# A change to a kernel

A Trainium2 kernel in Tile. Each change is traced through the code before it is run; then its result is given, and at the end why.

## The inputs

From the reference program:

~~~python
D_MODEL = 1024
BATCH = 1
SEQ = 2048
DEPTH = 1
GRID_W = 64
MEM_TOKENS = 256
MLSTM_HEADS = 4
MLSTM_QK_DIM = 64
MLSTM_V_DIM = 128
MLSTM_CHUNK = 64
MLSTM_CONV = 5
NA_HEADS = 8
NA_HEAD_DIM = 32
NA_WIN_ROWS = 8
NA_WIN_COLS = 16
MEM_HEADS = 4
MEM_HEAD_DIM = 64
N_BRANCH = 3
D_FF = 4 * D_MODEL
EPS = 1e-6
MLSTM_QK_W = MLSTM_HEADS * MLSTM_QK_DIM
MLSTM_V_W = MLSTM_HEADS * MLSTM_V_DIM
NA_W = NA_HEADS * NA_HEAD_DIM
MEM_W = MEM_HEADS * MEM_HEAD_DIM
IN_SPLITS = (2 * MLSTM_QK_W, MLSTM_V_W, MLSTM_V_W, 2 * MLSTM_HEADS, 2 * MLSTM_HEADS,
             3 * NA_W, MEM_W, N_BRANCH * D_MODEL)
D_IN = sum(IN_SPLITS)
kernel_name = 'hybrid_mlstm_natten_memxattn_block'
_drawn_inputs = setup_inputs
def setup_inputs(seed: int = 0) -> dict:
    key = jax.random.key(seed)
    ks = jax.random.split(key, 24)
    nrm = lambda k, shape, scale: jax.random.normal(k, shape, jnp.float32) * scale
    gain = lambda k, shape: 1.0 + 0.1 * jax.random.normal(k, shape, jnp.float32)
    L = DEPTH
    f_bias = (jnp.linspace(3.0, 6.0, MLSTM_HEADS, dtype=jnp.float32)[None, None, :]
              + nrm(ks[8], (L, 2, MLSTM_HEADS), 0.1))
    return {
        'x': nrm(ks[0], (BATCH, SEQ, D_MODEL), 1.0),
        'mem': nrm(ks[1], (BATCH, MEM_TOKENS, D_MODEL), 1.0),
        'g_mix': gain(ks[2], (L, D_MODEL)),
        'w_in': nrm(ks[3], (L, D_MODEL, D_IN), D_MODEL ** -0.5),
        'conv_w': nrm(ks[4], (L, MLSTM_CONV, 2 * MLSTM_QK_W), MLSTM_CONV ** -0.5),
        'conv_b': nrm(ks[5], (L, 2 * MLSTM_QK_W), 0.02),
        'b_igate': nrm(ks[6], (L, 2, MLSTM_HEADS), 0.1),
        'b_fgate': f_bias,
        'g_mlstm': gain(ks[7], (L, MLSTM_V_W)),
        'w_proj_mlstm': nrm(ks[9], (L, MLSTM_V_W, D_MODEL), MLSTM_V_W ** -0.5),
        'g_na_q': gain(ks[10], (L, NA_HEAD_DIM)),
        'g_na_k': gain(ks[11], (L, NA_HEAD_DIM)),
        'rpb': nrm(ks[12], (L, NA_HEADS, 2 * NA_WIN_ROWS - 1, 2 * NA_WIN_COLS - 1), 0.1),
        'w_proj_na': nrm(ks[13], (L, NA_W, D_MODEL), NA_W ** -0.5),
        'g_mem': gain(ks[14], (L, D_MODEL)),
        'w_mem_kv': nrm(ks[15], (L, D_MODEL, 2 * MEM_W), D_MODEL ** -0.5),
        'g_mem_q': gain(ks[16], (L, MEM_HEAD_DIM)),
        'g_mem_k': gain(ks[17], (L, MEM_HEAD_DIM)),
        'w_proj_mem': nrm(ks[18], (L, MEM_W, D_MODEL), MEM_W ** -0.5),
        'w_out': nrm(ks[19], (L, D_MODEL, D_MODEL), D_MODEL ** -0.5),
        'g_ffn': gain(ks[20], (L, D_MODEL)),
        'w_up': nrm(ks[21], (L, D_MODEL, D_FF), D_MODEL ** -0.5),
        'w_down': nrm(ks[22], (L, D_FF, D_MODEL), D_FF ** -0.5),
    }
def setup_inputs(seed=0):
    import zlib
    import numpy as np
    out = dict(_drawn_inputs(seed))
    spreads = {}
    factors = {'conv_b': 32.004,
     'b_igate': 64.0,
     'g_na_q': 6.629,
     'g_na_k': 6.582,
     'rpb': 28.737,
     'g_mem': 6.754,
     'g_mem_q': 8.0,
     'g_mem_k': 8.0,
     'g_mlstm': 7.255}
    for name, (base, spread) in spreads.items():
        noise = np.random.default_rng([zlib.crc32(name.encode()), seed]).standard_normal(out[name].shape)
        drawn = base * np.exp(spread * noise) if base else spread * noise
        out[name] = __import__('jax').numpy.asarray(drawn.astype(out[name].dtype))
    for name, factor in factors.items():
        out[name] = (out[name] * factor).astype(out[name].dtype)
    return out
~~~

## The kernel

This version passes the check below. Parts that the changes do not touch are left out, as marked.

~~~python
import numpy as np
import concourse.bass as bass
from concourse import mybir
F32 = mybir.dt.float32
F32R = mybir.dt.float32r
BF16 = mybir.dt.bfloat16
AF = mybir.ActivationFunctionType
ALU = mybir.AluOpType
AX = mybir.AxisListType
PSUM = bass.MemoryType.PSUM
DRAM = bass.MemoryType.DRAM
D = 1024
S = 2048
TB = 512
LOW = 200
LATER = 60
TICKS_2, START_2 = 4, 20
EV = {1: 2, 2: 2, 3: 9}
XT = 2
MEM_T, MEM_R = 6, 3
POOL_W = 4
LATER_3 = 6
STORE = 'sync'
ORDER_0 = (2, 3, 0, 1)
WSP, WRAW, AHEAD = 5, 3, 5
NB = S // TB
EPS = 1e-6
NEG = -1e30
FF = 4096
ROWS, GW = 32, 64
GATES_1 = [2, 3]
GATES_2 = [1, 0]
SPILL = [0, 1]
NA_RATE = {0: 1, 1: 1, 2: 1, 3: 2}
def units(g):
    def navm(w):
        return [(np.concatenate([w[q:q + 256, 2064:2576], w[q:q + 256, 1536:1552]], axis=1)
                 .reshape(2, 128, 528).transpose(1, 0, 2), 2) for q in range(0, 1024, 256)]
    def ch(w):
        return [(w[:, c:c + 128].reshape(8, 128, 128).transpose(1, 0, 2), 8) for c in range(0, w.shape[1], 128)]
    def tok(w):
        return [(w[q:q + 256, c:c + 512].reshape(2, 128, 512).transpose(1, 0, 2), 2)
                for c in range(0, w.shape[1], 512) for q in range(0, w.shape[0], 256)]
    win = g["w_in"]
    mlp = []
    for c in range(0, FF, 512):
        mlp += ch(g["w_up"][:, c:c + 512]) + tok(g["w_down"][c:c + 512])
    return dict(w_mem_kv=tok(g["w_mem_kv"]), naqk=tok(win[:, 1552:2064]), qk=ch(win[:, 0:512]),
                v=tok(win[:, 512:1024]),
                gate=ch(win[:, 2576:5648]), o=tok(win[:, 1024:1536]),
                proj=ch(np.concatenate([g["w_proj_mlstm"], g["w_proj_na"], g["w_proj_mem"]])),
                w_out=tok(g["w_out"]), mlp=mlp, navm=navm(win))
def unit_index():
    shapes = dict(w_in=(D, 5648), w_mem_kv=(D, 512), w_proj_mlstm=(512, D), w_proj_na=(256, D),
                  w_proj_mem=(256, D), w_out=(D, D), w_up=(D, FF), w_down=(FF, D))
    out, n = {}, 0
    for name, us in units({k: np.zeros(v, np.int8) for k, v in shapes.items()}).items():
        out[name] = [(n + i, nk) for i, (_, nk) in enumerate(us)]
        n += len(us)
    return out
class Body:
    def __init__(self, tc, a):
        self.tc, self.nc, self.a = tc, tc.nc, a
        self.n = self.nw = 0
        self.later = LATER
        self.streams, self.qkq, self.memq, self.aux_end = [], [], [], False
        self.na_ready, self.na_end, self.na_rate, self.tk = [], False, 1, 0
        self.jobs = []
        self.wplan, self.wready = self.plan(), []
    def t(self, tag, shape, bufs, dt=F32):
        self.n += 1
        return self.p_a.tile(list(shape), dt, name=f"{tag}_{self.n}", tag=tag, bufs=bufs)
    def ev(self):
        return self.t("ev", [128, 512], self.ev_bufs)
    def store(self, dst, src):
        getattr(self.nc, STORE).dma_start(dst, src)
    def ps(self, tag, shape=(128, 512)):
        self.n += 1
        return self.p_ps.tile(list(shape), F32, name=f"{tag}_{self.n}", tag=tag, padded_shape=[128, 512] if len(shape) == 2 else None)
    def tick(self):
        f = self.jobs.pop(0) if self.jobs else None
        if f:
            f()
        for g in list(self.streams):
            try:
                next(g)
            except StopIteration:
                self.streams.remove(g)
        self.tk = (self.tk + 1) % 4
    def drain(self):
        while self.streams:
            self.tick()
    def unit_stream(self, q, lanes):
        live = [None] * len(lanes)
        while q or any(live) or not self.aux_end:
            for i, ticks in enumerate(lanes):
                if self.tk not in ticks:
                    continue
                while live[i] or q:
                    live[i] = live[i] or q.pop(0)
                    try:
                        next(live[i])
                        break
                    except StopIteration:
                        live[i] = None
            yield
    def plan(self):
        u = unit_index()
        out = list(u["w_mem_kv"])
        for b in range(NB):
            for n in ("naqk", "qk", "navm", "v"):
                out += u[n]
            if b in GATES_1:
                out += u["gate"]
            out += u["o"]
        for g in GATES_2:
            out += u["gate"]
        return out + (2 * (u["proj"] + u["w_out"]) + u["mlp"]) * (NB // 2)
    def fetch(self):
# ... lines 120 to 122 left out
        raw = self.p_w.tile([128, 1056], F32, name=f"wr_{self.n}", tag="wraw", bufs=WRAW)
        w = self.p_w.tile([128, 2, 1056], F32R, name=f"ws_{self.n}", tag="wsp", bufs=WSP)
# ... lines 125 to 129 left out
        self.tc.cur_priority = prio + self.later
        nc.scalar.activation(w[:, 0], raw, AF.Copy)
        self.nw += 1
        eng = nc.gpsimd if self.nw % POOL_W == 0 else nc.vector
# ... lines 134 to 136 left out
    def take(self, n=4):
        while len(self.wready) < n + AHEAD and self.wplan:
            self.fetch()
        w, self.wready = self.wready[:n], self.wready[n:]
        return w
    def mm3(self, out, lhs, rhs, first, last):
        mm = self.nc.tensor.matmul
        mm(out, lhs[0], rhs[0], start=first, stop=False)
        mm(out, lhs[0], rhs[1], start=False, stop=False)
        mm(out, lhs[1], rhs[0], start=False, stop=last)
    def run(self):
        tc = self.tc
        with tc.tile_pool(name="c", bufs=1) as self.p_c, \
             tc.tile_pool(name="dr", bufs=1, space=DRAM) as self.p_d, \
             tc.tile_pool(name="w", bufs=1) as self.p_w:
            with tc.manual_schedule(engines={mybir.EngineType.PE}):
                self.phases()
    def psum(self, fn, **bufs):
        with self.tc.tile_pool(name="ps" + fn.__name__, bufs=1, space=PSUM) as pool:
            self.p_ps = PsPool(pool, bufs)
            fn()
    def phases(self):
        tc = self.tc
        self.consts()
        self.scratch()
        with tc.tile_pool(name="h", bufs=1) as self.p_h:
            with tc.tile_pool(name="x", bufs=1) as self.p_x, \
                 tc.tile_pool(name="p1", bufs=1) as self.p_a:
                self.ev_bufs = EV[1]
                self.psum(self.phase_1, mm=2, tr=3, mx=3)
            with tc.tile_pool(name="p2", bufs=1) as self.p_a:
                self.ev_bufs = EV[2]
                self.psum(self.phase_2, mm=2, pn=2, mx=4)
            with tc.tile_pool(name="p3", bufs=1) as self.p_a:
                self.ev_bufs = EV[3]
                self.psum(self.phase_3, mm=5, tr=3)
        self.debug()
    def debug(self):
        for k, ap in self.a.items():
            if k.startswith("dbg_"):
                src = self.scr[k[4:]]
                if isinstance(src, list):
                    for i, s in enumerate(src):
                        self.nc.sync.dma_start(ap[i], s)
                else:
                    self.nc.sync.dma_start(ap, src)
    def consts(self):
        nc, a = self.nc, self.a
        ct = lambda name, shape, dt=F32: self.p_c.tile(shape, dt, name=name)
        self.ident = ct("ident", [128, 128])
        nc.vector.memset(self.ident, 0.0)
        nc.gpsimd.affine_select(out=self.ident, in_=self.ident, compare_op=ALU.not_equal, fill=1.0,
                                base=0, pattern=[[-1, 128]], channel_multiplier=1)
        self.mhalf = ct("mhalf", [128, 16])
        nc.vector.memset(self.mhalf, -0.5)
        self.gbc = ct("gbc", [128, D])
    def scratch(self):
        d = lambda name, shape, dt=F32: self.p_d.tile(shape, dt, name=name)
        self.scr = dict(
            qk=d("s_qk", [128, 4, S]),
            v=[d(f"s_v{b}", [TB, 512]) for b in range(NB)],
            og=[d(f"s_o{b}", [TB, 512]) for b in range(NB)],
            gate=[d(f"s_g{b}", [24, 128, TB]) for b in range(NB)],
            qs=d("s_qs", [128, 8, 2, 2, 2, 128]),
            ks=d("s_ks", [128, 2, 2, S]),
            vna=d("s_vna", [2, ROWS, 40, 256]),
            hf=[d(f"s_hf{c}", [128, 512]) for c in range(S // 128)],
            hna=d("s_hna", [128, 2, 2, S]),
            hmem=d("s_hmem", [128, 2, 2, S]),
            ig=d("s_ig", [8, S]),
            fg=d("s_fg", [8, S]),
            lf=d("s_lf", [8, S]),
            w=[[d(f"s_w{i}{b}", [4, TB]) for b in range(NB)] for i in range(2)],
            hm=[d(f"s_hm{b}", [128, 2, 4, TB]) for b in range(NB)],
            hT={b: d(f"s_hT{b}", [128, 2, 8, TB]) for b in SPILL},
        )
    def rstd(self, ss, n, tag):
        nc = self.nc
        k = ss.shape[1]
        self.n += 1
        r = self.p_c.tile([128, k], F32, name=f"rs_{self.n}", tag="rs" + tag, bufs=4)
        nc.gpsimd.tensor_scalar(r, ss, 1.0 / n, EPS, ALU.mult, ALU.add)
        nc.gpsimd.tensor_tensor(r, r, self.mhalf[:, :k], ALU.pow)
        return r
    def small(self, k, tag):
        self.n += 1
        return self.p_c.tile([128, k], F32, name=f"sm_{self.n}", tag=f"sm{tag}{k}", bufs=12)
    def prep(self, xt, gbc, out, junk):
        nc = self.nc
        ss = self.small(1, "x")
        nc.scalar.activation(junk, xt, AF.Square, accum_out=ss)
        r = self.rstd(ss, D, "x")
        nc.vector.scalar_tensor_tensor(out, xt, r, gbc, ALU.mult, ALU.mult)
    def trans_part(self, xh, dst, t, g):
        nc = self.nc
        p = self.ps("tr", (128, 4, 128))
        for j in range(4):
            nc.tensor.transpose(p[:, j], xh[:, j * 128:(j + 1) * 128], self.ident)
        hi = dst[:, 0, 4 * g:4 * g + 4, t * 128:(t + 1) * 128]
        lo = dst[:, 1, 4 * g:4 * g + 4, t * 128:(t + 1) * 128]
        nc.scalar.activation(hi, p, AF.Copy)
        nc.vector.tensor_tensor(lo, p, hi.bitcast(F32), ALU.subtract)
    def trans(self, xh, dst, t, later=0):
        jobs = [lambda g=g: self.trans_part(xh[:, g * 512:g * 512 + 512], dst, t, g) for g in range(2)]
        if later:
            self.jobs += [None] * (later - len(self.jobs) - 1) + jobs
        else:
            for f in jobs:
                f()
    def load_norm(self, src, gbc, gsrc=None, xt=None):
        self.n += 1
        if xt is None:
            xt = self.p_x.tile([128, D], F32, name=f"xt_{self.n}", tag="xt", bufs=XT)
        self.nc.sync.dma_start(xt, src)
        if gsrc:
            self.nc.sync.dma_start(gbc, gsrc)
        junk = self.p_x.tile([128, D], BF16, name=f"xq_{self.n}", tag="xq", bufs=1)
        self.prep(xt, gbc, xt, junk)
        return xt
    def phase_1(self):
        nc, a = self.nc, self.a
        p_a = self.p_a
        nc.scalar.activation(p_a.tile([128, 16], F32, name="warm"), self.mhalf, AF.Exp)
        self.xorder = [(0, t) for t in ORDER_0] + [(b, t) for b in range(1, NB) for t in range(4)]
        self.xhs = []
        self.hT = self.p_h.tile([128, 2, 8, TB], F32R, name="hT", tag="hT", bufs=1)
        self.streams = [self.unit_stream(self.qkq, [(1,)]), self.unit_stream(self.memq, [(0, 2)]), self.na_stream()]
        self.mem_setup()
        self.bif = p_a.tile([16, 1], F32, name="bif")
        nc.sync.dma_start(self.bif, a["b_if"])
        cw = p_a.tile([128, 4, 6], F32, name="cw")
        nc.sync.dma_start(cw, a["conv_wb"])
        self.cw = p_a.tile([128, 4, 6], F32, name="cws")
        nc.vector.tensor_scalar(self.cw[:, 0:2], cw[:, 0:2], 1.0 / 16, None, ALU.mult)
        nc.vector.tensor_scalar(self.cw[:, 2:4], cw[:, 2:4], 0.5, None, ALU.mult)
        self.halo = p_a.tile([128, 4, 4], F32, name="halo")
        nc.vector.memset(self.halo, 0.0)
        gna = p_a.tile([128, 2], F32, name="gna_raw")
        nc.sync.dma_start(gna, a["g_na"])
        self.gna = p_a.tile([128, 2], F32, name="gna")
        nc.vector.tensor_scalar(self.gna[:, 0:1], gna[:, 0:1], 32 ** -0.5, None, ALU.mult)
        nc.vector.tensor_copy(self.gna[:, 1:2], gna[:, 1:2])
        for b in range(NB):
            self.na_rate = NA_RATE[b]
            self.block_a(b)
        self.aux_end = self.na_end = True
        self.drain()
    def prep_x(self, gsrc=None, xt=None):
        if self.xorder:
            b, t = self.xorder.pop(0)
            r0 = b * TB + t * 128
            self.xhs.append((self.load_norm(self.a["x"][r0:r0 + 128], self.gbc, gsrc, xt), t))
    def trans_x(self, later=1):
        if self.xhs:
            xh, t = self.xhs.pop(0)
            self.trans(xh, self.hT, t, later)
    def lhs_tok(self, hT, k, t):
        sl = slice(t * 128, (t + 1) * 128)
        return hT[:, 0, k, sl], hT[:, 1, k, sl]
    def tok_group(self, lhsT, w, t, cols=slice(0, 512), every=2):
        p = self.ps("mm")[:, :cols.stop - cols.start]
        for k in range(8):
            wk = w[k // 2]
            self.mm3(p, self.lhs_tok(lhsT, k, t), (wk[:, 0, k % 2, cols], wk[:, 1, k % 2, cols]), k == 0, k == 7)
            if k % every == every - 1:
                self.tick()
        return p
    def ch_group(self, w, rhs, ks=range(8)):
        p = self.ps("mm")
        for k in ks:
            self.mm3(p, (w[:, 0, k], w[:, 1, k]), (rhs[:, 0, k], rhs[:, 1, k]), k == ks[0], k == ks[-1])
            if k % 2:
                self.tick()
        return p
    def block_a(self, b):
# ... lines 312 to 314 left out
        for i, t in enumerate(ORDER_0 if b == 0 else range(4)):
            if i == 0 or b == 0 and i < 3:
                self.trans_x()
            if b and i == 0 or b == 0 and i == 3:
                self.prep_x()
            if b == 0 and i == MEM_R:
                self.mem_rms()
            p = self.tok_group(hT, w, t)
            z = self.t("zna", [128, 512], 3)
            nc.scalar.activation(z, p, AF.Copy)
            self.qkq.append(self.na_qk(b, t, z.rearrange("p (a b) -> p a b", b=32)))
        if b in SPILL:
            for k in range(8):
                self.jobs += [lambda k=k: self.store(self.scr["hT"][b][:, :, k], hT[:, :, k].bitcast(F32)), None]
        for c in range(4):
            self.conv(b, c, self.ch_group(self.take(1)[0], hT))
        w = self.take(4)
        zif = self.t("zif", [128, 4, 16], 1)
        for t in range(4):
            p = self.tok_group(hT, w, t, slice(0, 256), 4)
            s = self.ev()[:, 0:256]
            nc.scalar.activation(s, p, AF.Copy)
            for half in range(2):
                for r in range(2):
                    p0 = r * 64 + half * 24
                    self.store(self.scr["vna"][half, 8 * b + 2 * t + r], s[p0:p0 + 40])
            p = self.tok_group(hT, w, t, slice(256, 528), 4)
            z = self.t("zm", [128, 256], 4)
            nc.vector.tensor_copy(z, p[:, 0:256])
            nc.scalar.activation(zif[:, t], p[:, 256:272], AF.Copy)
            self.memq.append(self.mem_unit(b, t, z))
        for g in {0: [0], 1: [1, 2], 2: [3, 4], 3: [5, 6, 7]}[b]:
# ... lines 347 to 349 left out
        for t in range(4):
            p = self.tok_group(hT, w, t)
            s = self.ev()
            nc.scalar.activation(s, p, AF.Copy)
            self.store(self.scr["v"][b][t * 128:(t + 1) * 128], s)
        if b in GATES_1:
            for j in range(24):
                self.gate(b, j)
        w = self.take(4)
        for t in range(4):
# ... lines 360 to 363 left out
            s = self.ev()
            nc.scalar.activation(s, p, AF.Tanh, scale=0.5)
            self.store(self.scr["og"][b][t * 128:(t + 1) * 128], s)
            if b == NB - 1:
                ts = slice(t * 128, (t + 1) * 128)
                src = self.scr["hT"][GATES_2[0]]
                if t < 3:
# ... lines 371 to 375 left out
    def if_rows(self, b, zif):
        nc = self.nc
        p = self.ps("tr", (128, 4, 128))
        for t in range(4):
            nc.tensor.transpose(p[0:16, t], zif[:, t], self.ident)
        s = self.ev()
        nc.scalar.activation(s[0:16], p[0:16].rearrange("p a b -> p (a b)"), AF.Identity, bias=self.bif)
        for j, name in enumerate(("ig", "fg")):
            self.store(self.scr[name][:, b * TB:(b + 1) * TB], s[8 * j:8 * j + 8])
    def gate(self, b, j):
        p = self.ch_group(self.take(1)[0], self.hT)
        s = self.ev()
        self.nc.scalar.activation(s, p, AF.Tanh, scale=0.5)
        self.store(self.scr["gate"][b][j], s)
    def late_gates(self, more):
        while self.gq and more():
            b, j = self.gq.pop(0)
            if j == 0 and b != GATES_2[0]:
                for k in range(0, 8, 2):
                    self.nc.sync.dma_start(self.hT[:, :, k:k + 2].bitcast(F32), self.scr["hT"][b][:, :, k:k + 2])
                for _ in range(TICKS_2):
                    self.tick()
            self.gate(b, j)
    def phase_2(self):
        nc, a = self.nc, self.a
        self.ml_consts()
        self.ml_logsig()
        self.streams = [self.ml_stream()]
        self.gq = [(b, j) for b in GATES_2 for j in range(24)]
        self.late_gates(lambda: self.streams)
        self.drain()
    def ml_stream(self):
        for _ in range(START_2):
            yield
        dirs = [list(range(16)), list(range(15, -1, -1))]
        live = [[], []]
        when = {0: [(2, 0)], 1: [(1, 1), (2, 1), (0, 1)], 2: [(3, 0), (1, 2)], 3: [(1, 3)]}
        d = 0
        while any(dirs) or any(live[0]) or any(live[1]):
            c = dirs[d].pop(0) if dirs[d] else None
            if c is not None and c % 4 == (0, 3)[d]:
                self.ml_block(d, c // 4)
            live[d] = [None if c is None else self.ml_chunk(d, c)] + live[d][:3]
            for tick in range(4):
                for age, _ in when[tick]:
                    if age < len(live[d]) and live[d][age]:
                        next(live[d][age], None)
                yield
            if len(live[d]) == 4:
                live[d][3] = None
            d = 1 - d
    def conv(self, b, c, p):
        nc = self.nc
        last = b == NB - 1
        n = TB + 2 if last else TB
        self.n += 1
        z = self.p_a.tile([128, TB + 6], F32, name=f"cz_{self.n}", tag="cz", bufs=2)
        nc.vector.tensor_copy(z[:, 0:4], self.halo[:, c])
        nc.scalar.activation(z[:, 4:4 + TB], p, AF.Copy)
        if last:
            nc.vector.memset(z[:, 4 + TB:], 0.0)
# ... lines 437 to 440 left out
        y = self.p_a.tile([128, TB + 2], F32, name=f"cy_{self.n}", tag="cy", bufs=2)[:, :n]
# ... lines 442 to 444 left out
        th = self.p_a.tile([128, TB + 2], F32, name=f"ct_{self.n}", tag="cy", bufs=2)[:, :n]
        nc.scalar.activation(th, y, AF.Tanh, scale=8.0 if c < 2 else 1.0)
        nc.vector.scalar_tensor_tensor(y, th, 1.0, y, ALU.add, ALU.mult)
        j0 = 2 if b == 0 else 0
        t0 = b * TB - 2
        self.store(self.scr["qk"][:, c, t0 + j0:t0 + n], y[:, j0:n])
        self.tc.cur_priority -= LOW
    def ml_consts(self):
        nc, p = self.nc, self.p_a
        t = lambda name, shape, dt=F32: p.tile(shape, dt, name=name)
# ... lines 455 to 482 left out
    def row(self, tag, shape, bufs=2):
        self.n += 1
        return self.p_a.tile(list(shape), F32, name=f"{tag}_{self.n}", tag=tag, bufs=bufs)
    def quarters(self):
        x = self.ev()
        return [x[:, i * 128:i * 128 + 128] for i in range(4)]
    def ml_logsig(self):
# ... lines 490 to 493 left out
        nc.scalar.activation(e, f, AF.Abs)
        nc.scalar.activation(e, e, AF.Exp, scale=-1.0)
        nc.vector.tensor_scalar(u, e, 1.0, None, ALU.add)
        nc.scalar.activation(l, u, AF.Ln)
        nc.vector.scalar_tensor_tensor(u, u, -1.0, e, ALU.add, ALU.subtract)
        nc.scalar.activation(e, l, AF.Exp, scale=-1.0)
        nc.vector.tensor_tensor(u, u, e, ALU.mult)
        nc.vector.tensor_tensor(l, l, u, ALU.subtract)
        nc.vector.scalar_tensor_tensor(l, f, 0.0, l, ALU.min, ALU.subtract)
        self.store(view(self.scr["lf"]), l)
    def ml_block(self, d, b):
        nc = self.nc
        n = b if d == 0 else 3 - b
        hs = slice(32 * d, 32 * d + 4)
        if d == 0:
            self.packs.append({x: self.row("r_" + x, (36, TB + (x == "m")), bufs=1) for x in "ifbmw"})
        P = {x: y[hs] for x, y in self.packs[n].items()}
        ig, lf, bs, m, w = (P[x] for x in "ifbmw")
# ... lines 512 to 519 left out
        nc.vector.tensor_copy(carry, m[:, TB:] if d == 0 else m[:, 0:1])
        lo = slice(32 - 32 * d, 36 - 32 * d)
        at, rp = self.at[d, n % 2], self.rp[d, n % 2]
        a, r = ig, bs
        nc.vector.tensor_tensor(a, ig, bs, ALU.subtract)
        nc.scalar.activation(at[hs], a, AF.Copy)
        nc.vector.tensor_tensor(at[lo], a, at[hs].bitcast(F32), ALU.subtract)
        nc.vector.tensor_tensor(r, bs, cm, ALU.subtract)
        nc.scalar.activation(rp[hs].bitcast(F32R), r, AF.Copy)
        nc.vector.tensor_tensor(rp[lo], r, rp[hs], ALU.subtract)
        ms = (m[:, 0:TB] if d == 0 else m[:, 1:]).rearrange("p (c t) -> p c t", t=128)
        ms = ms[:, :, 0:1] if d == 0 else ms[:, :, 127:128]
        nc.vector.tensor_tensor(w.rearrange("p (c t) -> p c t", t=128), r.rearrange("p (c t) -> p c t", t=128),
                                ms.to_broadcast([4, 4, 128]), ALU.add)
        nc.scalar.activation(w, w, AF.Exp)
        self.store(self.scr["w"][d][b], w)
        p = self.ps("mx", (128, 4, 128))
        for c in range(4):
            nc.tensor.transpose(p[:, c, 0:4], cm[:, c * 128:(c + 1) * 128], self.ident[hs, hs])
        em = self.row(f"r_em{d}", (128, 4, 4))
        nc.scalar.activation(em, p[:, :, 0:4], AF.Exp, scale=-1.0)
        self.rows[d, b] = dict(at=at, rp=rp, em=em)
    def ml_chunk(self, d, c):
        nc = self.nc
        b, cc = c // 4, c % 4
        cs = slice(cc * 128, cc * 128 + 128)
        first = c == (0 if d == 0 else 15)
        final = c == (15 if d == 0 else 0)
        tl = 127 if d == 0 else 0
        R = self.rows[d, b]
        qk = self.t(f"qk{d}", [128, 4, 128], 2)
        nc.sync.dma_start(qk, self.scr["qk"][:, :, c * 128:(c + 1) * 128])
        v1 = self.t(f"v1{d}", [128, 4, 129], 2)
        nc.gpsimd.memset(v1[:, :, 128:129], 1.0)
        nc.sync.dma_start(v1[:, :, 0:128], self.scr["v"][b][cs].rearrange("t (h e) -> t h e", h=4))
        rd = self.rd[d, c % 2]
        if not first:
            wb = self.row(f"wb{d}", (128, 2, 128), bufs=4)
            for i in range(2):
                nc.sync.dma_start(wb[i * 64:i * 64 + 64], self.scr["w"][d][b][i::2, cs].unsqueeze(0).to_broadcast([64, 2, 128]))
        nc.gpsimd.tensor_tensor(rd[64:100], self.bd, R["rp"][:, cs].unsqueeze(1).to_broadcast([36, 4, 128]), ALU.mult)
        yield
        pd = self.ps("mx", (128, 4, 128))
        nc.tensor.matmul(pd, R["at"][:, cs], rd, start=True, stop=True)
        de = self.t(f"de{d}", [128, 4, 128], 1)
        nc.scalar.activation(de, pd, AF.Exp)
        nc.gpsimd.affine_select(out=de, in_=de, compare_op=ALU.is_ge, fill=0.0, base=0,
                                pattern=[[0, 4], [1, 128] if d == 0 else [-1, 128]],
                                channel_multiplier=-1 if d == 0 else 1)
        yield
        pt = self.t(f"pt{d}", [128, 4, 128], 2)
        par = lambda x, i: x.rearrange("p (a b) t -> p a b t", b=2)[:, :, i]
        psc = [self.ps("mx", (128, 2, 128)) for _ in range(2)]
        for j in range(2):
            for i in range(2):
                hp = slice(i * 64, i * 64 + 64)
                nc.tensor.matmul(psc[i][:, j], qk[hp, 2 + j], qk[hp, j], start=True, stop=True)
        for i in range(2):
            nc.vector.tensor_tensor(par(pt, i), psc[i], par(de, i), ALU.mult)
        yield
        pkw = self.ps("mx")
        pk = pkw[:, 0:256].rearrange("p (a b) -> p a b", b=64)
        if not final:
            for j in range(2):
                nc.tensor.transpose(pkw[:, j * 128:(j + 1) * 128], qk[:, 2 + j], self.ident)
            kw = self.row(f"kw{d}", (128, 4, 64), bufs=2)
            nc.vector.tensor_tensor(kw, pk, de[:, :, tl:tl + 1].to_broadcast([128, 4, 64]), ALU.mult)
        if not first:
            qw = self.row(f"qw{d}", (128, 2, 128), bufs=2)
            nc.gpsimd.tensor_tensor(qw, qk[:, 0:2], wb, ALU.mult)
        second = c >= 8 if d == 0 else c < 8
        if second:
            og = self.t(f"og{d}", [128, 512], 1)
            nc.sync.dma_start(og, self.scr["og"][b][cs])
            nc.vector.scalar_tensor_tensor(og, og, 1.0, self.gml, ALU.add, ALU.mult)
        yield
        if second:
            hf = self.t(f"hf{d}", [128, 4, 128], 1)
            nc.sync.dma_start(hf, self.scr["hf"][c].rearrange("t (h e) -> t h e", h=4))
        C = self.state[d]
        pn = [self.ps("pn", (128, 2, 129)) for _ in range(2)]
        for j in range(2):
            for h in (2 * j, 2 * j + 1):
                nc.tensor.matmul(pn[h % 2][:, j], pt[:, h], v1[:, h], start=True, stop=first)
            for h in (2 * j, 2 * j + 1) if not first else ():
                hp = slice((h % 2) * 64, (h % 2) * 64 + 64)
                nc.tensor.matmul(pn[h % 2][:, j], qw[hp, j], C[hp, j], start=False, stop=True)
        yield
        if not final:
            pu = self.ps("mx", (128, 2, 129))
            for h in range(4):
                hp = slice((h % 2) * 64, (h % 2) * 64 + 64)
                nc.tensor.matmul(pu[hp, h // 2], kw[:, h], v1[:, h], start=True, stop=True)
            Cn = self.row("C%d" % d, (128, 2, 129))
            for j in range(2):
                if first:
                    nc.vector.tensor_copy(Cn[:, j], pu[:, j])
                else:
                    nc.vector.scalar_tensor_tensor(Cn[:, j], C[:, j], wb[:, j, tl:tl + 1],
                                                   pu[:, j], ALU.mult, ALU.add)
            self.state[d] = Cn
        den = self.small(4, "l")
        for j in range(2):
            nc.scalar.activation(den[:, j::2], pn[j][:, :, 128], AF.Abs)
        nc.vector.tensor_tensor(den, den, R["em"][:, cc], ALU.max)
        rec = self.small(4, "l")
        nc.vector.reciprocal(rec, den)
        h = self.t(f"h{d}", [128, 4, 128], 2)
        for j in range(2):
            nc.vector.tensor_tensor(par(h, j), pn[j][:, :, 0:128],
                                    rec[:, j::2].unsqueeze(2).to_broadcast([128, 2, 128]), ALU.mult)
        if not second:
            self.store(self.scr["hf"][c], h.rearrange("p a b -> p (a b)"))
            return
        nc.vector.tensor_tensor(h, h, hf, ALU.add)
        ss = self.small(4, "l")
        for i in range(4):
            nc.scalar.activation(hf[:, i], h[:, i], AF.Square, accum_out=ss[:, i:i + 1])
        rs = self.rstd(ss, 128, "l")
        nc.vector.tensor_tensor(h, h, rs.unsqueeze(2).to_broadcast([128, 4, 128]), ALU.mult)
        h2 = h.rearrange("p a b -> p (a b)")
        nc.vector.tensor_tensor(h2, h2, og, ALU.mult)
        yield
        p = self.ps("tr", (128, 4, 128))
        for j in range(4):
            nc.tensor.transpose(p[:, j], h[:, j], self.ident)
        hm = self.t("hm", [128, 2, 4, 128], 1, F32R)
        nc.scalar.activation(hm[:, 0], p, AF.Copy)
        nc.vector.tensor_tensor(hm[:, 1], p, hm[:, 0].bitcast(F32), ALU.subtract)
        for l in range(2):
            self.store(self.scr["hm"][b][:, l, :, cs], hm[:, l].bitcast(F32))
        yield
    def na_qk(self, b, t, z):
        nc = self.nc
        sq = self.t("sq", [128, 16, 32], 1)
        nc.gpsimd.tensor_tensor(sq, z, z, ALU.mult)
        ss = self.small(16, "q")
        nc.vector.tensor_reduce(ss, sq, AX.X, ALU.add)
        r = self.rstd(ss, 32, "q")
        yield
        nc.gpsimd.tensor_tensor(z, z, r.unsqueeze(2).to_broadcast([128, 16, 32]), ALU.mult)
        yield
        pt = self.ps("tr", (128, 4, 128))
        zf = z.rearrange("p a b -> p (a b)")
        for i in range(4):
            nc.tensor.transpose(pt[:, i], zf[:, i * 128:(i + 1) * 128], self.ident)
        if t % 2 == 0:
            self.stq = self.t("stq", [128, 2, 2, 2, 128], 1, F32R)
        rows = slice(t % 2 * 64, t % 2 * 64 + 64)
        g = self.gna[:, 0:1]
        for hg in range(2):
            pv = pt[:, hg].rearrange("p (r f c) -> p f r c", r=2, f=2)
            hi, lo = (self.stq[:, hg, l, :, rows].rearrange("p f (r c) -> p f r c", r=2) for l in range(2))
            nc.scalar.activation(hi, pv, AF.Copy, scale=g)
            for f in range(2):
                nc.vector.scalar_tensor_tensor(lo[:, f], pv[:, f], g, hi[:, f].bitcast(F32), ALU.mult, ALU.subtract)
        if t % 2 == 1:
            fl = lambda x: x.rearrange("p a b c d -> p (a b c d)")
            self.store(fl(self.scr["qs"][:, 2 * b + t // 2]), fl(self.stq).bitcast(F32))
        stk = self.t("stk", [128, 2, 2, 128], 1, F32R)
        g = self.gna[:, 1:2]
        nc.scalar.activation(stk[:, :, 0], pt[:, 2:4], AF.Copy, scale=g)
        nc.vector.scalar_tensor_tensor(stk[:, :, 1], pt[:, 2:4], g, stk[:, :, 0].bitcast(F32), ALU.mult, ALU.subtract)
        t0 = b * TB + t * 128
        self.store(self.scr["ks"][:, :, :, t0:t0 + 128].rearrange("p a b t -> p (a b) t"),
                   stk.rearrange("p a b t -> p (a b) t").bitcast(F32))
    def na_stream(self):
        todo, fetched, prev, ready = [], [], [None, None], []
        cur = last = None
        while True:
            while self.na_ready:
                g = self.na_ready.pop(0)
                todo += [(g, hg, half) for hg in range(2) for half in range(2)]
            if todo and not fetched and (cur is None or cur["h"] > 0):
                last = self.na_unit(*todo.pop(0), last)
                fetched.append(last)
            if cur is None and not fetched and self.na_end and not any(prev) and not ready:
                return
            lane = self.tk // 2
# ... lines 699 to 704 left out
            else:
                for x in ready[:1] if lane == 0 else []:
                    ready.remove(x)
                    self.na_values(x)
                if lane == 1 or self.na_rate == 2:
                    if cur is None and fetched and fetched[0]["wait"] <= 0:
                        cur = fetched.pop(0)
                    if cur:
# ... lines 713 to 716 left out
            for u in fetched:
                u["wait"] -= 1
            yield
    def na_load_qk(self, g, hg, kr0, nr):
        nc = self.nc
        q = self.p_a.tile([96, 4, 256], F32R, name=f"naq{g}_{hg}", tag="naq", bufs=2)
        k = self.p_a.tile([96, 4, 11 * 64], F32R, name=f"nak{g}_{hg}", tag="nak", bufs=2)
        qs = self.scr["qs"][:, g, hg].rearrange("(h d) l f t -> d h l (f t)", d=32)
        ks = self.scr["ks"][:, hg, :, kr0 * 64:(kr0 + nr) * 64].rearrange("(h d) l t -> d h l t", d=32)
        for i, (lq, lk) in enumerate(((0, 0), (0, 1), (1, 0))):
            ds = slice(32 * i, 32 * i + 32)
            nc.sync.dma_start(q[ds].bitcast(F32), qs[:, :, lq])
            nc.sync.dma_start(k[ds, :, :nr * 64].bitcast(F32), ks[:, :, lk])
        return q, k
    def na_unit(self, g, hg, half, before):
# ... lines 732 to 734 left out
        u = dict(g=g, hg=hg, half=half, nk=nr * 40, pts=[], h=0, wait=4)
        u["qk"] = before["qk"] if half else self.na_load_qk(g, hg, kr0, nr)
        u["kts"] = [(3 * i, min(3, nr - 3 * i)) for i in range((nr + 2) // 3)]
        u["ho"] = before["ho"] if half else self.t("nho", [128, 2, 256], 1, F32R)
        u["bias"] = []
        for h in range(4):
            bias = self.p_a.tile([128, 440], F32, name=f"nab{g}_{hg}_{half}_{h}", tag="nab", bufs=4)
# ... lines 742 to 744 left out
        vt = self.p_a.tile([120, 4, 128], F32, name=f"nav{g}_{hg}_{half}", tag="nav", bufs=2)
# ... lines 746 to 751 left out
    def na_scores(self, u, h):
        nc = self.nc
        q, k = u["qk"]
        nk, c0 = u["nk"], 24 * u["half"]
        psc = self.ps("mx")
        kl = k[:, h, :nk // 40 * 64].rearrange("p (r c) -> p r c", c=64)[:, :, c0:c0 + 40]
        nc.tensor.matmul(psc[:, :nk], q[:, h, u["half"] * 128:u["half"] * 128 + 128], kl, start=True, stop=True)
        sb = self.t("nsb", [128, 512], 2)
        mx = self.small(1, "n")
        nc.vector.tensor_tensor_reduce(sb[:, :nk], psc[:, :nk], u["bias"][h][:, :nk], -1.0, 3e38, ALU.add, ALU.min, mx)
        sm = self.small(1, "n")
        nc.scalar.activation(sb[:, :nk], sb[:, :nk], AF.Exp, scale=-1.0, bias=mx, accum_out=sm)
        rs = self.small(1, "n")
        nc.vector.reciprocal(rs, sm)
        nc.vector.tensor_scalar(sb[:, :nk], sb[:, :nk], rs, None, ALU.mult)
        kp = len(u["kts"]) * 120
        if kp > nk:
            nc.gpsimd.memset(sb[:, nk:kp], 0.0)
        return u, h, sb
    def na_transpose(self, u, h, sb):
        nc = self.nc
        nkt = len(u["kts"])
        ptp = self.ps("tr", (128, 4, 128))
        for j in range(nkt):
            nc.tensor.transpose(ptp[0:120, j], sb[:, j * 120:(j + 1) * 120], self.ident)
        pt = self.t("npt", [120, 4, 128], 4)
        if h % 2 == 0:
            nc.scalar.activation(pt[:, :nkt], ptp[0:120, :nkt], AF.Copy)
        else:
            nc.vector.tensor_copy(pt[:, :nkt], ptp[0:120, :nkt])
        u["pts"].append(pt)
    def na_values(self, u):
        nc = self.nc
        g, hg, half, ho, kts, pts = (u[x] for x in ("g", "hg", "half", "ho", "kts", "pts"))
        po = self.ps("mx")[:, 0:128]
        for j, (r0, n) in enumerate(kts):
            for h in range(4):
                nc.tensor.matmul(po[h * 32:(h + 1) * 32], u["vt"][:n * 40, j, h * 32:(h + 1) * 32], pts[h][:n * 40, j],
                                 start=j == 0, stop=j == len(kts) - 1, tile_position=(0, h * 32))
        hv = ho.rearrange("p l (r c) -> p l r c", c=64)[:, :, :, half * 32:half * 32 + 32]
        pv = po.rearrange("p (r c) -> p r c", c=32)
        nc.scalar.activation(hv[:, 0], pv, AF.Copy)
        nc.vector.tensor_tensor(hv[:, 1], pv, hv[:, 0].bitcast(F32), ALU.subtract)
        if half == 1:
            self.store(self.scr["hna"][:, :, hg, g * 256:(g + 1) * 256], ho.bitcast(F32))
    def mem_setup(self):
        nc, a, p_a = self.nc, self.a, self.p_a
        gm = p_a.tile([128, 8], F32, name="gmem")
        nc.sync.dma_start(gm, a["g_mem"])
        mT = p_a.tile([128, 4 * 704], F32, name="memT", tag="nak", bufs=2)[:, :2 * D].rearrange("p (k t) -> p k t", k=8)
        later, self.later = self.later, 0
        for k in range(0, 8, 2):
            nc.sync.dma_start(mT[:, k:k + 2], a["memT"][k * 128:(k + 2) * 128].rearrange("(k p) t -> p k t", p=128))
            for i in (k, k + 1):
                hi, lo, g = self.hT[:, 0, i, 0:256], self.hT[:, 1, i, 0:256], gm[:, i:i + 1]
                nc.scalar.activation(hi, mT[:, i], AF.Copy, scale=g)
                nc.vector.scalar_tensor_tensor(lo, mT[:, i], g, hi.bitcast(F32), ALU.mult, ALU.subtract)
            self.fetch()
# ... lines 810 to 814 left out
        xs = p_a.tile([128, 4 * 704], F32, name="xstage", tag="nak", bufs=2)
        for i in range(2):
            self.prep_x(xt=xs[:, i * D:(i + 1) * D])
        gq = p_a.tile([128, 2], F32, name="gmqk_raw")
        nc.sync.dma_start(gq, a["g_mem_qk"])
        self.gmqk = p_a.tile([128, 2], F32, name="gmqk")
        nc.vector.tensor_scalar(self.gmqk[:, 0:1], gq[:, 0:1], 0.125, None, ALU.mult)
        nc.vector.tensor_copy(self.gmqk[:, 1:2], gq[:, 1:2])
        self.mk = p_a.tile([128, 2, 2, 256], F32R, name="mk")
        self.mv = p_a.tile([128, 2, 256], F32, name="mv")
        ps = [self.ps("mx") for _ in range(2)]
        self.trans_x(MEM_T)
        for k in range(8):
            wk = w[k // 2]
            for t in range(2):
                self.mm3(ps[t], self.lhs_tok(self.hT, k, t), (wk[:, 0, k % 2], wk[:, 1, k % 2]), k == 0, k == 7)
            self.tick()
        self.memz = []
        for t, p in enumerate(ps):
            z = self.t("zm", [128, 256], 4)
            nc.scalar.activation(z, p[:, 0:256], AF.Copy)
            nc.vector.tensor_copy(self.mv[:, t], p[:, 256:512])
            self.memz.append(z)
    def mem_rms(self):
        nc, a, p_a = self.nc, self.a, self.p_a
        mt = p_a.tile([128, 4 * 704], F32, name="mtok", tag="nak", bufs=2)[:, :2 * D].rearrange("p (t c) -> p t c", t=2)
        nc.sync.dma_start(mt, a["mem"].rearrange("(t p) c -> p t c", p=128))
        ss = self.small(2, "x")
        for t in range(2):
            junk = self.p_x.tile([128, D], BF16, name=f"mjunk{t}", tag="xq", bufs=1)
            nc.scalar.activation(junk, mt[:, t], AF.Square, accum_out=ss[:, t:t + 1])
        rm = self.rstd(ss, D, "m")
        self.memq += [self.mem_keys(t, z, rm[:, t:t + 1]) for t, z in enumerate(self.memz)]
    def mem_keys(self, t, z, rm):
        nc = self.nc
        nc.vector.tensor_scalar(z, z, rm, None, ALU.mult)
        nc.vector.tensor_scalar(self.mv[:, t], self.mv[:, t], rm, None, ALU.mult)
        yield from self.mem_norm(z)
        yield
        self.mem_trans(z, self.mk[:, :, :, t * 128:(t + 1) * 128], self.gmqk[:, 1:2])
    def mem_norm(self, z):
        nc = self.nc
        z4 = z.rearrange("p (h e) -> p h e", h=4)
        sq = self.t("sq", [128, 16, 32], 1).rearrange("p (h x) e -> p h (x e)", h=4)[:, :, 0:64]
        nc.gpsimd.tensor_tensor(sq, z4, z4, ALU.mult)
        ss = self.small(4, "m")
        nc.vector.tensor_reduce(ss, sq, AX.X, ALU.add)
        r = self.rstd(ss, 64, "m")
        yield
        nc.gpsimd.tensor_tensor(z4, z4, r.unsqueeze(2).to_broadcast([128, 4, 64]), ALU.mult)
    def mem_trans(self, z, dst, g):
        nc = self.nc
        pt = self.ps("tr", (128, 4, 128))[:, 0:2]
        for p in range(2):
            nc.tensor.transpose(pt[:, p], z[:, p * 128:(p + 1) * 128], self.ident)
        nc.scalar.activation(dst[:, 0], pt, AF.Copy, scale=g)
        nc.vector.scalar_tensor_tensor(dst[:, 1], pt, g, dst[:, 0].bitcast(F32), ALU.mult, ALU.subtract)
# ... lines 872 to 880 left out
        psc = [self.ps("mx", (128, 2, 256)) for _ in range(2)]
# ... lines 882 to 909 left out
        po = self.ps("mx", (128, 4, 128))
# ... lines 911 to 921 left out
    def phase_3(self):
        nc, a = self.nc, self.a
        A, C = (self.t(n, [128, 2, 8, TB], 1, F32R) for n in "AC")
        B = self.hT
# ... lines 926 to 937 left out
    def load_mix(self, b, mix):
        ts = slice(b * TB, (b + 1) * TB)
        for k in range(0, 8, 2):
            for l in range(2):
                if k < 4:
                    src = self.scr["hm"][b][:, l, k:k + 2]
                else:
                    src = self.scr["hna" if k < 6 else "hmem"][:, l, :, ts]
                self.nc.sync.dma_start(mix[:, l, k:k + 2].bitcast(F32), src)
# ... lines 947 to 1006 left out
                        p = self.ps("mm")
# ... lines 1008 to 1017 left out
class PsPool:
    def __init__(self, pool, bufs):
        self.pool, self.bufs = pool, bufs
    def tile(self, shape, dt, name, tag, padded_shape=None):
        n = int(np.prod(shape[1:]))
        if tag not in self.bufs:
            tag = "mx"
        t = self.pool.tile([128, 512], dt, name=name, tag=tag, bufs=self.bufs[tag])
        t = t[:, :n]
        if len(shape) == 3:
            t = t.rearrange("p (a b) -> p a b", b=shape[2])
        return t
# ... lines 1030 to 1046 left out
def layout(inp):
# ... lines 1048 to 1055 left out
    return dict(
# ... lines 1057 to 1059 left out
        g_na=np.stack([np.tile(g["g_na_q"], 4), np.tile(g["g_na_k"], 4)], axis=1),
        g_mem_qk=np.stack([np.tile(g["g_mem_q"], 2), np.tile(g["g_mem_k"], 2)], axis=1),
        rpb=_rpb_layout(g["rpb"]))
def kernel(**inputs):
# ... lines 1064 to 1068 left out
    for k, v in layout({k: np.asarray(v) for k, v in inputs.items()}).items():
        v = np.ascontiguousarray(v)
        arrays[f"in_{k}_dram"] = v
        a[k] = nc.dram_tensor(f"in_{k}_dram", v.shape, mybir.dt.from_np(v.dtype), kind="ExternalInput").ap()
    a["out"] = nc.dram_tensor("out_0_dram", (S, D), F32, kind="ExternalOutput").ap()
# ... lines 1074 to 1078 left out
~~~

## The check

Each version is built for the chip and then run in the instruction-level simulator with its race detector on. The run must end, and the outputs must be finite and agree with the reference within bounds. A version can fail by a data race, a semaphore race, a deadlock, NaN or inf, wrong values, a read of memory that it has not written, or a refusal by the build. The simulator fills memory that was never written with NaN and refuses most reads of bytes that still belong to an earlier tile. Tile gives a tile its slot at its first write; tiles of one tag take their slots in the order in which the code first writes them, while other ready work may be reordered; a deadlock over slots is found when the kernel is built. The race detector takes semaphore waits and drains, with what follows from them, as order. Queue order serves between TensorE's matmuls and transposes, except in the row-tile case below; on another engine it does not order a compute instruction's write after an earlier compute instruction's read, whatever the distance. It also counts as data races, when nothing orders them, two engines on one PSUM bank and 32-partition quadrant, reads included; two matmuls from different row tiles of one tiling mode into one bank and quadrant; and two Pool instructions in which different Q7 cores both read or both write the same 16 partitions, the cores being counted from each operand's start partition. A wait on an engine's compute instruction covers its earlier compute instructions. Most reads of SBUF or PSUM bytes last written under another tensor's name are refused, padding included.

## Change 1, to the kernel above

~~~diff
--- before.py
+++ after.py
@@ -166,7 +166,7 @@
                 self.psum(self.phase_1, mm=2, tr=3, mx=3)
             with tc.tile_pool(name="p2", bufs=1) as self.p_a:
                 self.ev_bufs = EV[2]
-                self.psum(self.phase_2, mm=2, pn=2, mx=4)
+                self.psum(self.phase_2, mm=2, pn=4, mx=2)
             with tc.tile_pool(name="p3", bufs=1) as self.p_a:
                 self.ev_bufs = EV[3]
                 self.psum(self.phase_3, mm=5, tr=3)
@@ -201,6 +201,7 @@
             ks=d("s_ks", [128, 2, 2, S]),
             vna=d("s_vna", [2, ROWS, 40, 256]),
             hf=[d(f"s_hf{c}", [128, 512]) for c in range(S // 128)],
+            sk=[d(f"s_sk{c}", [128, 6, 128]) for c in range(S // 128)],
             hna=d("s_hna", [128, 2, 2, S]),
             hmem=d("s_hmem", [128, 2, 2, S]),
             ig=d("s_ig", [8, S]),
@@ -409,7 +410,7 @@
             yield
         dirs = [list(range(16)), list(range(15, -1, -1))]
         live = [[], []]
-        when = {0: [(2, 0)], 1: [(1, 1), (2, 1), (0, 1)], 2: [(3, 0), (1, 2)], 3: [(1, 3)]}
+        when = {0: [(2, 0)], 1: [(1, 1), (2, 1), (3, 0)], 2: [(1, 2)], 3: [(3, 0), (1, 3), (0, 1)]}
         d = 0
         while any(dirs) or any(live[0]) or any(live[1]):
             c = dirs[d].pop(0) if dirs[d] else None
@@ -547,14 +548,21 @@
         final = c == (15 if d == 0 else 0)
         tl = 127 if d == 0 else 0
         R = self.rows[d, b]
+        second = c >= 8 if d == 0 else c < 8
+        given = second and (d, c) != (0, 8)
+        gives = not second and (d, c) != (1, 8)
+        sk = self.t(f"sk{d}", [128, 6, 128], 1) if given or gives else None
+        if given:
+            nc.sync.dma_start(sk, self.scr["sk"][c])
         qk = self.t(f"qk{d}", [128, 4, 128], 2)
-        nc.sync.dma_start(qk, self.scr["qk"][:, :, c * 128:(c + 1) * 128])
+        nqk = 2 if given else 4
+        nc.sync.dma_start(qk[:, :nqk], self.scr["qk"][:, :nqk, c * 128:(c + 1) * 128])
         v1 = self.t(f"v1{d}", [128, 4, 129], 2)
         nc.gpsimd.memset(v1[:, :, 128:129], 1.0)
         nc.sync.dma_start(v1[:, :, 0:128], self.scr["v"][b][cs].rearrange("t (h e) -> t h e", h=4))
         rd = self.rd[d, c % 2]
         if not first:
-            wb = self.row(f"wb{d}", (128, 2, 128), bufs=4)
+            wb = self.row(f"wb{d}", (128, 2, 128), bufs=3)
             for i in range(2):
                 nc.sync.dma_start(wb[i * 64:i * 64 + 64], self.scr["w"][d][b][i::2, cs].unsqueeze(0).to_broadcast([64, 2, 128]))
         nc.gpsimd.tensor_tensor(rd[64:100], self.bd, R["rp"][:, cs].unsqueeze(1).to_broadcast([36, 4, 128]), ALU.mult)
@@ -567,27 +575,37 @@
                                 pattern=[[0, 4], [1, 128] if d == 0 else [-1, 128]],
                                 channel_multiplier=-1 if d == 0 else 1)
         yield
-        pt = self.t(f"pt{d}", [128, 4, 128], 2)
+        pt = self.t(f"pt{d}", [128, 4, 128], 1)
         par = lambda x, i: x.rearrange("p (a b) t -> p a b t", b=2)[:, :, i]
-        psc = [self.ps("mx", (128, 2, 128)) for _ in range(2)]
-        for j in range(2):
+        if given:
+            nc.vector.tensor_tensor(pt, sk[:, 0:4], de, ALU.mult)
+        else:
+            psc = [self.ps("mx", (128, 2, 128)) for _ in range(2)]
+            for j in range(2):
+                for i in range(2):
+                    hp = slice(i * 64, i * 64 + 64)
+                    nc.tensor.matmul(psc[i][:, j], qk[hp, 2 + j], qk[hp, j], start=True, stop=True)
             for i in range(2):
-                hp = slice(i * 64, i * 64 + 64)
-                nc.tensor.matmul(psc[i][:, j], qk[hp, 2 + j], qk[hp, j], start=True, stop=True)
-        for i in range(2):
-            nc.vector.tensor_tensor(par(pt, i), psc[i], par(de, i), ALU.mult)
-        yield
-        pkw = self.ps("mx")
-        pk = pkw[:, 0:256].rearrange("p (a b) -> p a b", b=64)
+                nc.vector.tensor_tensor(par(pt, i), psc[i], par(de, i), ALU.mult)
+                if gives:
+                    nc.scalar.activation(par(sk[:, 0:4], i), psc[i], AF.Copy)
+        yield
+        if given:
+            pk = sk[:, 4:6]
+        elif gives or not final:
+            pk = self.ps("mx")[:, 0:256].rearrange("p (a b) -> p a b", b=128)
+            for j in range(2):
+                nc.tensor.transpose(pk[:, j], qk[:, 2 + j], self.ident)
+            if gives:
+                nc.scalar.activation(sk[:, 4:6], pk, AF.Copy)
+                self.store(self.scr["sk"][c], sk)
         if not final:
-            for j in range(2):
-                nc.tensor.transpose(pkw[:, j * 128:(j + 1) * 128], qk[:, 2 + j], self.ident)
             kw = self.row(f"kw{d}", (128, 4, 64), bufs=2)
-            nc.vector.tensor_tensor(kw, pk, de[:, :, tl:tl + 1].to_broadcast([128, 4, 64]), ALU.mult)
+            nc.vector.tensor_tensor(kw, pk.rearrange("p a (b e) -> p (a b) e", e=64),
+                                    de[:, :, tl:tl + 1].to_broadcast([128, 4, 64]), ALU.mult)
         if not first:
             qw = self.row(f"qw{d}", (128, 2, 128), bufs=2)
             nc.gpsimd.tensor_tensor(qw, qk[:, 0:2], wb, ALU.mult)
-        second = c >= 8 if d == 0 else c < 8
         if second:
             og = self.t(f"og{d}", [128, 512], 1)
             nc.sync.dma_start(og, self.scr["og"][b][cs])
@@ -636,7 +654,9 @@
         for i in range(4):
             nc.scalar.activation(hf[:, i], h[:, i], AF.Square, accum_out=ss[:, i:i + 1])
         rs = self.rstd(ss, 128, "l")
-        nc.vector.tensor_tensor(h, h, rs.unsqueeze(2).to_broadcast([128, 4, 128]), ALU.mult)
+        yield
+        for i in range(4):
+            nc.scalar.activation(h[:, i], h[:, i], AF.Copy, scale=rs[:, i:i + 1])
         h2 = h.rearrange("p a b -> p (a b)")
         nc.vector.tensor_tensor(h2, h2, og, ALU.mult)
         yield
~~~

### Trace

1. The hunks, in the diff's order.
 - `phase_2` PSUM: `pn` goes 2 to 4 banks and `mx` 4 to 2; with `mm=2` the total stays at 8.
 - `scratch`: 16 DRAM tiles `s_sk{c}`, [128, 6, 128].
 - `when`: age 0 moves from tick 1 to tick 3, and age 3 is called at ticks 1 and 3.
 - Start of `ml_chunk`: `second` is computed early, `given`/`gives` are new, tile `sk{d}` (1 buf) and its load are new, `qk` loads 2 or 4 planes, `wb` goes from 4 to 3 bufs.
 - Scores: `pt` goes from 2 to 1 buf; scores come from `sk`, or from `psc` with a ScalarE copy into `sk`. Key transpose `pk` comes from `sk` or PSUM, with a copy and a store.
 - Tail: one more `yield` after `rs`, and four ScalarE scalings replace one VectorE multiply.

2. Do the calls match the segments? The new body of a second chunk has S1 loads, S2 `de`, S3 `pt`, S4 `kw`/`og`, S5 `pn`, S6 state and `rs`, S7 scaling, S8 transpose. Calls: age 0 once (tick 3), age 1 three times (1, 2, 3), age 2 twice (0, 1), age 3 twice (1, 3), eight in all. S8 ends in a `yield`, and `live[d][3] = None` then drops it. A first-half chunk returns in S6, and `next(..., None)` absorbs the two later calls.

3. Who writes `scr["sk"][c]` before it is read? Round 2i starts chunk i for d=0; round 2i+1 starts chunk 15-i for d=1.
 - Givers are d=0 c=0..7 and d=1 c=15..9. Takers are d=1 c=7..0 and d=0 c=9..15.
 - Tightest pair c=7: started in round 14, stored in S4 of round 16 tick 3; d=1 loads it in S1 of round 17 tick 3.
 - c=9: started in round 13 by d=1, stored in round 15; d=0 loads in round 18.
 - c=8: d=1 starts in round 15 and would store in round 17 tick 3, but d=0 loads in round 16. `(d, c) != (0, 8)` and `!= (1, 8)` exclude exactly this chunk, and both sides compute it themselves.
 Each store is traced before its load on the same DRAM tile, so Tile puts a completion wait between them. `s_sk8` is merely never accessed.

4. Are the shared numbers the same? `psc[i][:, j]` is head 2j+i, and `par(sk[:, 0:4], i)` places it at plane 2j+i, so `sk[:, 0:4]` times `de` equals the earlier product. The scores do not depend on direction; `de` carries the mask. `pk[:, j]` is the transpose of `qk[:, 2 + j]`; `p a (b e) -> p (a b) e` gives head 2j+b with uniform stride 64, as the removed `b=64` view did. A giver fills planes 0:4 in S3 and 4:6 in S4 before the store, so no NaN plane leaves. A taker loads only `qk[:, :2]`; reads of `qk[:, 2 + j]` sit in the branches that are not `given`, and `qw` reads 0:2.

5. Single buffers. Let a chunk start in round R; the next one of its direction starts in R+2.
 - `pt`: last read by S5 in R+4 tick 0; the next first write is S3 in R+4 tick 2. Closed.
 - `sk`: last read in S4, R+2 tick 3; the next load is S1 of R+2 tick 3, and the list `[(3, 0), (1, 3), (0, 1)]` runs S4 before S1. Closed.
 - `wb`: last read in S6, R+4 tick 1; the next allocations are R+2 and R+4 tick 3, so two live suffice of three.
 - `v1`, two bufs: last read R+4 tick 1, while the second successor writes at R+4 tick 3. `rd` alternates and is read at R+2 tick 1, before R+4 reuses it.
 - `h`, two bufs: last read in S8 at R+6 tick 3; the second successor writes at R+8 tick 1. `hf`: last used R+4 tick 1, next load R+6 tick 0.

6. `og`, one buf: S4 loads it at R+2 tick 3, and the read `h2, h2, og` now lies in S7 at R+6 tick 1. The successor's S4 loads its `og` at R+4 tick 3, so that load is traced before the last read of its predecessor. Formerly the read was in S6 at R+4 tick 1, ahead of it. Is this a slot deadlock?
 The successor's DMA needs the release, which waits for the predecessor's S7. S7 needs `h`, `rs` and its own `og`, hence PE work only through the predecessor's S6. What needs the successor's `og`: its VectorE `scalar_tensor_tensor`, its S7, and its S8 transposes at R+8 tick 3. None precedes the predecessor's S7 in a dependency. PE alone is under `manual_schedule`; on SP and VectorE the blocked load and its consumer may be placed later. The PE instructions between R+4 tick 3 and R+6 tick 1 (`pn`, `pd`, `pu`, the gates' matmuls, any `ml_block` transposes and the other direction's) do not use `og`. The graph has no cycle; the load is only late.

7. Does `mx=2` deadlock against the fixed PE order? Tag `tr` also falls to `mx`. Code order per round: possible `ml_block` transpose, `pd`, `pu`, two `psc`, S8 `tr`, `pk`. `psc` takes both slots, after `pu` and whichever came before; their releases need `exp` into `de` (previous `de` last read at R+2 tick 3 in the earlier S4) and the `Cn` operations. `psc` itself is freed by the `pt` products, with `pt` free since tick 0, and by the `sk` copies. `tr` is freed by `hm`, whose slot waits on stores. `pk` is freed by `kw` and the `sk` copy; `kw` has two bufs, and the previous chunk's was read at tick 1. Every release rests on PE work earlier in the order. `pn` takes two of four and S6 frees them.

8. Does the added ScalarE read collide with the VectorE read of one bank? `par(pt, i)` and the `sk` copy both read `psc[i]`; `pk` is read by the copy and by `kw`. The Trainium skill's PSUM page makes even two simultaneous reads a collision. Both readers address one tile, and Tile serializes accesses of two engines to one bank within a tensor. The two transposes into one bank accumulate nothing, and clearing written-bits leaves the first's data in place.

9. Operand legality: `scale=rs[:, i:i + 1]` is a [128, 1] fp32 SBUF scale, which the Trainium skill's ScalarE page allows; `out` equals `in` with the same pattern. `pt` and `kw` in the `given` case take two SBUF inputs that both start at partition 0. `rs` has four bufs for use two rounds later, with only the other direction's allocations interleaved.

10. Space in `p2`: `sk` adds 2 × 3072 = 6144 bytes per partition; `pt` returns 2 × 2048 and `wb` 2 × 1024, also 6144. The net is zero.

11. State and `hf`: S5 of the successor at R+6 tick 0 follows S6 at R+4 tick 1, so `self.state[d]` is current. `hf[8]` is written in round 19 tick 1 and loaded in round 20 tick 0; the pair is traced in order. The left-out lines of `ml_block` keep their place at the round's start and those of `ml_consts` at the start of `phase_2`, and the verdict does not rest on them.

12. Weighing: no certain fault appeared. The riskiest access is the early `og` load into its single slot, closed by the absence of any PE or data dependence of S7 on the successor's `og`; next is the `sk` round trip, closed by the exclusion of chunk 8. The forecast is a pass, with residual risk in the slot scheduling of `og` and the two `mx` banks.

Verdict before the run: it passes the check (chance of passing: 83 in 100).

### Result

The version passed the check.

## Why change 1 passed

A near version was refused by the build:

~~~text
ValueError: Not enough space for pool "p2" with 114.5625 kb per partition, max_allocated=0 in MemoryType.SB. There was 114.03125 kb per partition left
  Pool allocated at kernel.py:167
  line 1093, in kernel: Body(tc, a).run()
  line 149, in run: with tc.tile_pool(name="c", bufs=1) as self.p_c, \
~~~

From that version to this one:

~~~diff
--- before.py
+++ after.py
@@ -167,5 +167,5 @@
             with tc.tile_pool(name="p2", bufs=1) as self.p_a:
                 self.ev_bufs = EV[2]
-                self.psum(self.phase_2, mm=2, pn=2, mx=4)
+                self.psum(self.phase_2, mm=2, pn=4, mx=2)
             with tc.tile_pool(name="p3", bufs=1) as self.p_a:
                 self.ev_bufs = EV[3]
@@ -411,5 +411,5 @@
         dirs = [list(range(16)), list(range(15, -1, -1))]
         live = [[], []]
-        when = {0: [(2, 0)], 1: [(1, 1), (2, 1)], 2: [(3, 0), (1, 2)], 3: [(1, 3), (0, 1)]}
+        when = {0: [(2, 0)], 1: [(1, 1), (2, 1), (3, 0)], 2: [(1, 2)], 3: [(3, 0), (1, 3), (0, 1)]}
         d = 0
         while any(dirs) or any(live[0]) or any(live[1]):
@@ -563,5 +563,5 @@
         rd = self.rd[d, c % 2]
         if not first:
-            wb = self.row(f"wb{d}", (128, 2, 128), bufs=2)
+            wb = self.row(f"wb{d}", (128, 2, 128), bufs=3)
             for i in range(2):
                 nc.sync.dma_start(wb[i * 64:i * 64 + 64], self.scr["w"][d][b][i::2, cs].unsqueeze(0).to_broadcast([64, 2, 128]))
@@ -576,5 +576,5 @@
                                 channel_multiplier=-1 if d == 0 else 1)
         yield
-        pt = self.t(f"pt{d}", [128, 4, 128], 2)
+        pt = self.t(f"pt{d}", [128, 4, 128], 1)
         par = lambda x, i: x.rearrange("p (a b) t -> p a b t", b=2)[:, :, i]
         if given:
@@ -655,5 +655,7 @@
             nc.scalar.activation(hf[:, i], h[:, i], AF.Square, accum_out=ss[:, i:i + 1])
         rs = self.rstd(ss, 128, "l")
-        nc.vector.tensor_tensor(h, h, rs.unsqueeze(2).to_broadcast([128, 4, 128]), ALU.mult)
+        yield
+        for i in range(4):
+            nc.scalar.activation(h[:, i], h[:, i], AF.Copy, scale=rs[:, i:i + 1])
         h2 = h.rearrange("p a b -> p (a b)")
         nc.vector.tensor_tensor(h2, h2, og, ALU.mult)
~~~

A tight place in this change is SBUF space in pool `p2`. The message states the rule: the near version asked for 114.5625 kb per partition where 114.03125 kb was left, 0.53125 kb (544 bytes) too much.

Of the lines that differ, only two change tile bytes in `p2`. `wb` is [128, 2, 128] fp32, 1024 bytes, and going from 2 to 3 bufs in two directions adds 2048. `pt` is [128, 4, 128], 2048 bytes, and going from 2 bufs to 1 in two directions returns 4096. The net is minus 2048, so by this sum the pool needs 112.5625 kb, 1504 bytes inside the limit. Against the earlier kernel, `sk` adds 6144 bytes and `pt` and `wb` return 6144. So `pt = self.t(f"pt{d}", [128, 4, 128], 1)` pays for the fit.

One buffer is safe by the order in `when`. A chunk started in round R has `pt` read last by the `pn` matmuls at R+4 tick 0, and its successor writes `pt` at R+4 tick 2. The near version's other behaviour was not run. The pass shows that the build found no slot deadlock over `og` or the two `mx` banks.

On a chip. No chip run of this version is shown, and a pass in the simulator leaves that open.

The trace in hindsight. Step 10 decided the space question: its net zero is right, and the near version's message agrees with it. It gave no total, because lines of `ml_consts` and `ml_block` are left out.

Step 9 is false in "with only the other direction's allocations interleaved". In tick 1, `(2, 1)` runs before `(3, 0)`, so the same direction's successor also calls `rstd` at R+6 tick 1 before the older chunk's scaling. Three `rs` tiles are then live, within the four buffers, so the outcome stands.

The other counts hold: eight calls per second-half chunk, the `sk` rounds, and the slots of `pt`, `wb`, `v1` and `h`. The result settles the doubts on `og` and `mx=2` for the build and the simulator.

To carry over. When a change adds a tile to an SBUF pool that is almost full, sum the bytes per partition over all bufs and both directions, and check that each buffer count lowered to pay for it still covers the tiles live at once under the new tick order.
